# A change to a kernel

A Trainium2 kernel in Tile. Each change is traced through the code before it is run; then its result is given, and at the end why.

## The inputs

From the reference program:

~~~python
D_MODEL = 1024
BATCH = 1
SEQ = 256
DEPTH = 2
CHUNK = 64
HG_HEADS = 4
HG_DK = 128
HG_W = HG_HEADS * HG_DK
RET_HEADS = 4
RET_DK = 128
RET_DV = 256
RET_QK = RET_HEADS * RET_DK
RET_V = RET_HEADS * RET_DV
ML_HEADS = 4
ML_DK = 128
ML_DV = 256
ML_QK = ML_HEADS * ML_DK
ML_V = ML_HEADS * ML_DV
CONV_W = 4
D_FF = 4 * D_MODEL
EPS = 1e-6
GATE_CAP = 15.0
ROPE_BASE = 10000.0
N_EVEN = (DEPTH + 1) // 2
N_ODD = DEPTH // 2
EVEN_IN = 4 * HG_W + 2 * RET_QK + 2 * RET_V
EVEN_OUT = HG_W + RET_V
ODD_IN = 2 * ML_QK + 2 * ML_V + 2 * ML_HEADS
DEPTH_2 = 1
N_HEADS_ATTN = 8
HEAD_DIM = 64
ATTN_WIDTH = N_HEADS_ATTN * HEAD_DIM
MOBA_BLOCK = 256
MOBA_TOPK = 3
Q_CHUNK = 32
ROPE_THETA = 500000.0
ROT_DIM = HEAD_DIM // 4
CONV_WIDTH = 512
CONV_K = 3
N_BRANCH = 2
IN_COLS = 3 * ATTN_WIDTH + 3 * CONV_WIDTH + N_BRANCH * D_MODEL
N_GROUPS = 4
EXPERTS_PER_GROUP = 8
N_EXPERTS = N_GROUPS * EXPERTS_PER_GROUP
TOPK_IN_GROUP = 2
D_EXPERT = 512
MOE_BLOCK = 128
N_MOD = 6
def setup_inputs(seed=0):
    out = dict(first_inputs(seed))
    for name, value in second_inputs(seed + 1).items():
        if name != "x":
            out[name + "_2"] = value
    return out
def setup_inputs(seed=0):
    import zlib
    import numpy as np
    out = dict(_drawn_inputs(seed))
    spreads = {}
    factors = {'hg_lower_bound': 2.865,
     'od_conv_b': 6.742,
     'b_ada_2': 5.265,
     'g_norm1_2': 8.0,
     'g_norm2_2': 35.877,
     'g_q_2': 64.0,
     'g_k_2': 64.0,
     'conv_b_2': 64.0,
     'b_rg_2': 64.0,
     'b_re_2': 64.0,
     'w_pa_2': 3.709}
    for name, (base, spread) in spreads.items():
        noise = np.random.default_rng([zlib.crc32(name.encode()), seed]).standard_normal(out[name].shape)
        drawn = base * np.exp(spread * noise) if base else spread * noise
        out[name] = __import__('jax').numpy.asarray(drawn.astype(out[name].dtype))
    for name, factor in factors.items():
        out[name] = (out[name] * factor).astype(out[name].dtype)
    return out
~~~

## The kernel

This version passes the check below. Parts that the changes do not touch are left out, as marked.

~~~python
from collections import deque
from contextlib import ExitStack
import numpy as np
import concourse.bass as bass
import concourse.tile as tile
from concourse import mybir
from concourse._compat import with_exitstack
F32 = mybir.dt.float32
F32R = mybir.dt.float32r
U8 = mybir.dt.uint8
BF16 = mybir.dt.bfloat16
I32 = mybir.dt.int32
AF = mybir.ActivationFunctionType
ALU = mybir.AluOpType
AX = mybir.AxisListType
PSUM = bass.MemoryType.PSUM
P = 128
EPS = 1e-6
NEG = -1e30
RA = 7
RC = 3
NB = 18
# ... lines 23 to 29 stand in the diff
    nc = tc.nc
    V, S, G, T = nc.vector, nc.scalar, nc.gpsimd, nc.tensor
    cp = ctx.enter_context(tc.tile_pool(name="cp", bufs=1))
    ps = ctx.enter_context(tc.tile_pool(name="ps", bufs=4, space=PSUM))
    smp = ctx.enter_context(tc.tile_pool(name="smp", bufs=24))
    ring = ctx.enter_context(tc.tile_pool(name="ring", bufs=RA))
    keep = ctx.enter_context(tc.tile_pool(name="keep", bufs=8))
    blk = ctx.enter_context(tc.tile_pool(name="blk", bufs=NB))
    b2 = ctx.enter_context(tc.tile_pool(name="b2", bufs=1, side="right"))
    whl_ctx = ctx.enter_context(ExitStack())
    whl = whl_ctx.enter_context(tc.tile_pool(name="whl", bufs=8, side="right"))
    def dump(name, ap):
        if dbg is not None and name in dbg:
            nc.sync.dma_start(dbg[name], ap)
    def b4(name, shape=(P, 1024), dt=F32):
        return blk.tile(list(shape), dt, tag="b", name=name)
    def k4(name, shape=(P, 1024), dt=F32):
        return keep.tile(list(shape), dt, tag="k", name=name)
    def small(name, n=16):
        t = smp.tile([P, 16], F32, tag="s", name=name)
        return t[:, :n]
    def psm(name, shape=(P, 512)):
        return ps.tile(list(shape), F32, tag="sm", name=name)
    def pmm(name, shape=(P, 1024)):
        return ps.tile(list(shape), F32, tag="mm", name=name, bufs=2)
    bg = deque()
# ... lines 56 to 58 left out
    def step(n):
        k = 0
        while k < n and k < len(bg):
            try:
                next(bg[k])
                k += 1
            except StopIteration:
                del bg[k]
    def drain():
        while bg:
            tick()
    def load_unit(src, u):
        raw = ring.tile([P, 4, 512], F32, tag="w", name="raw")
        nc.sync.dma_start(raw, src[u])
        return raw
# ... lines 74 to 82 left out
    def mm(o, l, r, start, stop):
        T.matmul(o, l, r, start=start, stop=stop, skip_group_check=True)
    def dense_a(src, units, xh, xl, name, ticks=1):
        pp = [psm(name + "0", (P, 2, 256)), psm(name + "1", (P, 2, 256))]
        n = len(units)
        for kb, u in enumerate(units):
            raw = load_unit(src, u)
            for k in range(4):
                wh, wl = split(raw, k)
                first, last = kb == 0 and k == 0, kb == n - 1 and k == 3
                for ft in range(4):
                    o, w = pp[ft // 2][:, ft % 2, :], wh[:, ft * P:(ft + 1) * P]
                    mm(o, w, xh[kb][:, k, :], first and ft % 2 == 0, False)
                    mm(o, w, xl[kb][:, k, :], False, False)
                for ft in range(4):
                    mm(pp[ft // 2][:, ft % 2, :], wl[:, ft * P:(ft + 1) * P], xh[kb][:, k, :], False, last)
                if k % 2 == 1:
                    tick(ticks)
        return pp
    def prod_b(o, xh, xl, c, wh, wl, first, last):
        mm(o, xh[:, c], wh, first, False)
        mm(o, xl[:, c], wh, False, False)
        mm(o, xh[:, c], wl, False, last)
    def dense_b(src, units, xh, xl, name=None, outs=None, first=True, last=True, ticks=1, rep=1):
        if outs is None:
            outs = [psm(name + "0"), psm(name + "1")]
        n = len(units)
        for kb, u in enumerate(units):
            raw = load_unit(src, u)
            for k in range(4):
                wh, wl = split(raw, k)
                f = first and kb == 0 and k == 0
                e = last and kb == n - 1 and k == 3
                for tt in range(2):
                    c = slice(tt * P, tt * P + P)
                    prod_b(outs[tt], xh[kb][:, k, :], xl[kb][:, k, :], c, wh, wl, f, e)
                if k % 2 == 1:
                    tick(ticks, rep)
        return outs
    def dense_first(src, units, xh, xl, name, between, raws=None, ws=()):
        outs = [psm(name + "0"), psm(name + "1")]
        ws = list(ws)
        for tt in range(2):
            c = slice(tt * P, tt * P + P)
            for kt in range(8):
                if kt == len(ws):
                    if kt % 4 == 0:
                        raw = raws[kt // 4] if raws else load_unit(src, units[kt // 4])
                    ws.append(split(raw, kt % 4))
                prod_b(outs[tt], xh[kt // 4][:, kt % 4, :], xl[kt // 4][:, kt % 4, :], c, *ws[kt], kt == 0, kt == 7)
# ... lines 133 to 141 stand in the diff
            raws = loaded[2 * kb:2 * kb + 2] if loaded else [load_unit(src, kb * 2), load_unit(src, kb * 2 + 1)]
            for nb in range(2):
                for k in ks:
                    wh, wl = split(raws[nb], k)
                    for tt in range(2):
                        c = slice(tt * P, tt * P + P)
                        prod_b(out(tt, nb), yh[kb][:, k, :], yl[kb][:, k, :], c, wh, wl,
                               first and kb == kbs[0] and k == 0, False)
                    if k % 2 == 1:
                        tick()
            if end:
                w = {(nb, k): split(raws[nb], k) for nb in range(2) for k in (2, 3)}
                for tt in range(2):
                    c = slice(tt * P, tt * P + P)
# ... lines 156 to 161 stand in the diff
        r = small(name + "r", n)
        G.tensor_tensor(r, v, mhalf[:, :n], op=ALU.pow)
        return r
    def rms_halves(pieces, keep=False):
        s = small("ss", 4)
        for i, p in enumerate(pieces):
            j = S.activation(junk, p, AF.Square, accum_out=s[:, i:i + 1])
            if keep:
                tc.keep_in_program_order(j)
        V.tensor_scalar(s[:, 2:3], s[:, 0:1], 1.0 / 1024, EPS, ALU.mult, ALU.add)
        V.scalar_tensor_tensor(s[:, 3:4], s[:, 1:2], 1.0 / 1024, s[:, 2:3], ALU.mult, ALU.add)
        r = small("rr", 1)
        G.tensor_tensor(r, s[:, 3:4], mhalf[:, :1], op=ALU.pow)
        return r
    def halves(t):
        return [t[:, 0:512], t[:, 512:1024]]
    def load_g(row):
        t = b4("gB")
        nc.sync.dma_start(t, row.partition_broadcast(P))
        return t
    def hilo(dst_h, dst_l, src):
        S.activation(dst_h, src, AF.Copy)
        V.tensor_sub(dst_l, src, dst_h.bitcast(F32))
    def xt_tiles(n, name, alloc=None):
        alloc = alloc or b4
        h, l = [], []
        for i in range(n):
            h.append(alloc(f"{name}h{i}", (P, 4, 256), F32R))
            l.append(alloc(f"{name}l{i}", (P, 4, 256), F32R))
        return h, l
    def trans_split(y, nk, tt, th, tl, kt0=0):
        for q in range(nk // 4):
            p = psm("tp", (P, 4, P))
            for j in range(4):
                T.transpose(p[:, j, :], y[:, (q * 4 + j) * P:(q * 4 + j + 1) * P], ident)
            c = slice(tt * P, tt * P + P)
            hilo(th[kt0 // 4 + q][:, :, c], tl[kt0 // 4 + q][:, :, c], p)
    def norm_g(x, gB, name, shiftB=None):
        xg = b4("xg")
# ... lines 201 to 216 left out
        for o, q, xx in zip(halves(xn), halves(t), halves(x)):
            V.scalar_tensor_tensor(o, q, r, xx, ALU.mult, ALU.add)
        return xn
    def gap(acc, x, gpost, gpre, name, fill, first, shiftB=None):
# ... lines 221 to 229 left out
        part = mod_end(p, fill)
# ... lines 231 to 233 left out
    def mlp(w1, w2, xh, xl, first, mid):
        acc = [pmm("acc0"), pmm("acc1")]
        def relu2(p, shape, pin=False):
# ... lines 237 to 243 left out
        def first_bg():
            sq = [relu2(p, (P, 512), True) for p in first]
            hh = b4("hh", (P, 4, 256), F32R)
# ... lines 247 to 255 left out
        for j in range(1, 8):
            pp = dense_a(w1, [2 * j, 2 * j + 1], xh, xl, "h")
            if j == 1:
                drain()
                prev = hs0
            hh = b4("hh", (P, 4, 256), F32R)
# ... lines 262 to 272 left out
    def norm_gate(o, nh, dv, name, extra=None):
        sq = b4(name + "sq", (P, nh * dv))
        S.activation(sq, o, AF.Square)
        ss = small(name + "ss", nh)
# ... lines 277 to 289 left out
    W = a["ev_w_in"]
    x = [k4("x0"), k4("x0")]
    raws = []
    for tt in range(2):
# ... lines 294 to 298 left out
    ident = packa[:, 0:P]
    hlb = packa[:, P:P + 12].rearrange("p (a h)->p a h", a=3)
    gcol = packa[:, P + 12:P + 20]
    mhalf = cp.tile([P, 16], F32, name="mhalf")
    junk = cp.tile([P, 512], BF16, name="junk")
    V.memset(mhalf, -0.5)
    xh, xl = xt_tiles(2, "x0")
# ... lines 306 to 327 left out
    for tt in range(2):
# ... lines 329 to 334 left out
    pk = {}
    at = 0
    for nm, n in PACK:
        pk[nm] = packg[:, at:at + n]
# ... lines 339 to 342 left out
    br = gr[:, 768:804]
    for o, src in ((ghg, "ev_hg_norm_g"), (gret, "ev_ret_norm_g"), (gml, "od_ml_norm_g"), (gr[:, 640:704], "g_q"),
                   (gr[:, 704:768], "g_k"), (br, "b_r")):
# ... lines 346 to 361 left out
    lb = b2.tile([P, 4], F32, name="lb")
# ... lines 363 to 390 left out
    drain()
# ... lines 392 to 397 left out
        for tt in range(2):
# ... lines 399 to 401 left out
        for tt in range(2):
# ... lines 403 to 449 left out
        for tt in range(2):
# ... lines 451 to 462 left out
    yh, yl = [], []
    bg.append(hgrn_bg())
    p = dense_b(W, [6, 7], xh, xl, "phg")
    for tt in range(2):
# ... lines 467 to 483 left out
    yh, yl = xt_tiles(3, "y0", k4)
# ... lines 485 to 487 left out
    def ret_bg():
        for i in range(2):
            for j in range(2):
                pb = slice(64 * j, 64 * j + 64)
# ... lines 492 to 500 left out
        for tt in range(2):
# ... lines 502 to 513 left out
    def gated(src, gate, func, g, nb, kt0):
        h = slice(nb * 512, nb * 512 + 512)
        for tt in range(2):
            S.activation(gate[tt], gate[tt], func)
            times_heads(gate[tt], g, 2)
        yield
        for tt in range(2):
            V.tensor_mul(src[tt][:, h], src[tt][:, h], gate[tt])
        yield
        for tt in range(2):
            trans_split(src[tt][:, h], 4, tt, yh, yl, kt0)
            yield
    bg.append(ret_bg())
    for nb in range(2):
        p = dense_b(W, [12 + 2 * nb, 13 + 2 * nb], xh, xl, "prv", ticks=2)
        for tt in range(2):
            S.activation(rv[tt][:, nb * 512:nb * 512 + 512], p[tt], AF.Copy)
    gpre = load_g(a["norm_g"][2:3, :])
    bg.append(ret_out())
    for nb in range(2):
        p = dense_b(W, [16 + 2 * nb, 17 + 2 * nb], xh, xl, "prg", ticks=2)
        gt = [b4("gt", (P, 512)), b4("gt", (P, 512))]
        for tt in range(2):
            S.activation(gt[tt], p[tt], AF.Copy)
        bg.append(gated(ry, gt, AF.Silu, gret, nb, 4 + 4 * nb))
    while len(bg) > 1:
        tick()
    acc = [pmm("acc0"), pmm("acc1")]
    dense_out(a["ev_w_out"], [0, 1], yh, yl, acc, True, False)
    drain()
    dense_out(a["ev_w_out"], [2], yh, yl, acc, False, True)
    scl = b2.tile([P, 8, 32], F32, name="scl")
    tc.keep_in_program_order(V.memset(scl, 0.0))
    tc.keep_in_program_order(S.activation(scl[:, :, 0], pk["c_col"], AF.Silu))
    iota1 = b2.tile([P, 32], F32, name="iota1")
    tc.keep_in_program_order(V.tensor_scalar_add(iota1, pk["iota"], 1.0))
    onesb = b2.tile([P, P], BF16, name="onesb")
    trib = b2.tile([P, P], BF16, name="trib")
# ... lines 552 to 557 stand in the diff
            for j in range(3):
                mm(p[32 * j:32 * j + 32, :], scl[:, kb * 4 + k, :], raws[j][:, k, :], kb == 0 and k == 0, False)
    def mod_end(p, nbs):
        for j, nb in enumerate(nbs):
            mm(p[32 * j:32 * j + 1, :], ident[0:12, nb:nb + 1], bada, False, True)
        part = b4("modp", (P, 512))
        S.activation(part[:96], p[:96], AF.Copy)
# ... lines 565 to 580 stand in the diff
    x, xh, xl, o = gap(acc, x, gpost, gpre, "x1", FILL[0], (a["w1_0"], [0, 1]))
    for tt in range(2):
        dump(f"x1_{tt}", x[tt])
    gg = []
    def mid(i):
        return lambda: gg.extend([load_g(a["norm_g"][i:i + 1, :]),
                                  load_g(a["norm_g"][i + 1:i + 2, :]) if i < 7 else None])
    acc = mlp(a["w1_0"], a["w2_0"], xh, xl, o, mid(3))
    wg = pk["wgate"].rearrange("p (k g)->p k g", k=8)
    wgh = k4("wgh", (P, 8, P), F32R)
    wgl = k4("wgl", (P, 8, P), F32R)
    G.memset(wgh.bitcast(F32), 0.0)
    G.memset(wgl.bitcast(F32), 0.0)
    for g in range(2):
        c, d = slice(32 * g, 32 * g + 4), slice(4 * g, 4 * g + 4)
        V.tensor_copy(wgh[:, :, c], wg[:, :, d])
        V.tensor_sub(wgl[:, :, c], wg[:, :, d], wgh[:, :, c].bitcast(F32))
    x, xh, xl, o = gap(acc, x, gg[0], gg[1], "x2", FILL[1], (a["od_w_in"], [4, 5]))
    rv = [b4("mv0"), b4("mv1")]
    for tt in range(2):
        S.activation(rv[tt][:, 0:512], o[tt], AF.Copy)
    for tt in range(2):
        dump(f"x2_{tt}", x[tt])
    W = a["od_w_in"]
    gb15 = b2.tile([4, 2], F32, name="gb15")
    tc.keep_in_program_order(V.tensor_scalar_mul(gb15, pk["gate_b"][0:4, :], 1.0 / 15.0))
    pg = psm("pg", (P, 512))
    n = 0
    for kt in range(8):
        h, l = xh[kt // 4][:, kt % 4, :], xl[kt // 4][:, kt % 4, :]
        for w, xx in ((wgh, h), (wgh, l), (wgl, h)):
            mm(pg[:, :256], w[:, kt, :], xx, n == 0, n == 23)
# ... lines 613 to 621 left out
    def wd_bg():
        V.tensor_scalar_mul(ig, ig, 15.0)
        S.activation(lf, lf, AF.Sigmoid, scale=15.0)
# ... lines 625 to 631 left out
        pc = psm("pc", (P, 4, 2, 4))
        for tt in range(2):
# ... lines 634 to 674 left out
    for i in range(2):
        pp = dense_a(W, [2 * i, 2 * i + 1], xh, xl, "pqk", 1 + i)
        src = b4("cvin", (P, 4, 256))
# ... lines 678 to 683 left out
        for tt in range(2):
# ... lines 685 to 701 left out
    for tt in range(2):
# ... lines 703 to 705 left out
    yh, yl = xt_tiles(2, "y1", k4)
    for nb in range(2):
        p = dense_b(W, [8 + 2 * nb, 9 + 2 * nb], xh, xl, "pog", rep=1 + nb)
        gt = [b4("gt", (P, 512)), b4("gt", (P, 512))]
        for tt in range(2):
# ... lines 711 to 714 left out
    acc = [pmm("acc0"), pmm("acc1")]
    dense_out(a["od_w_out"], [0], yh, yl, acc, True, False)
    drain()
    dense_out(a["od_w_out"], [1], yh, yl, acc, False, True)
    x, xh, xl, o = gap(acc, x, gg[0], gg[1], "x3", FILL[2], (a["w1_1"], [0, 1]))
    for tt in range(2):
        dump(f"x3_{tt}", x[tt])
    gg = []
    acc = mlp(a["w1_1"], a["w2_1"], xh, xl, o, mid(7))
    x, xh, xl, o = gap(acc, x, gg[0], modB[1], "x4", FILL[3], (a["w_in2"], [0, 1]), modB[0])
    for tt in range(2):
        dump(f"x4_{tt}", x[tt])
    cs8 = pk["cs8"].rearrange("p (a t i)->p a t i", a=2, t=2)
    cw2 = pk["conv_w2"].rearrange("p (f j)->p f j", f=4)
    cb2 = pk["conv_b2"]
    W = a["w_in2"]
    nat = []
    qkT = [b4("qT", (P, 4, 256)), b4("kT", (P, 4, 256))]
    yaT = {}
    def qk_bg(which):
        for tt in range(2):
            p = nat[which][:, tt, :]
            sq = b4("qsq", (P, 512))
            S.activation(sq, p, AF.Square)
            ss = small("qss", 8)
# ... lines 740 to 762 left out
    for which in range(3):
        p = dense_b(W, [2 * which, 2 * which + 1], xh, xl, "pqkv") if which else o
        n = b4("nat", (P, 2, 512))
        for tt in range(2):
# ... lines 767 to 771 left out
    def attn_bg():
# ... lines 773 to 775 left out
        for tt, hh in ((0, (0, 8)), (1, (0, 4)), (1, (4, 8))):
# ... lines 777 to 781 left out
            for h in range(*hh):
                pb = slice(64 * (h % 2), 64 * (h % 2) + 64)
# ... lines 784 to 786 left out
            if tt == 1:
                S.activation(st[:, :, 0:P], sp[:, :, 0:P], AF.Copy)
            V.tensor_add(st[:, :, ns - P:], sp[:, :, ns - P:], amask.unsqueeze(1).to_broadcast([P, nh, P]))
            m = small("am", nh)
            V.reduce_max(m, st, axis=AX.X)
            V.tensor_scalar_mul(m, m, -0.125)
            yield
            l = small("al", nh)
            for h in range(nh):
                S.activation(st[:, h, :], st[:, h, :], AF.Exp, bias=m[:, h:h + 1], scale=0.125,
                             accum_out=l[:, h:h + 1])
            V.reciprocal(l, l)
            V.tensor_mul(st, st, l.unsqueeze(2).to_broadcast([P, nh, ns]))
            yield
            for q in range(nh // 4):
                h0 = hh[0] + 4 * q
                for s in range(tt + 1):
                    pt = psm("apt", (P, 4, P))
                    for j in range(4):
                        T.transpose(pt[:, j, :], st[:, pos(h0 + j), s * P:s * P + P], ident)
                    if s == 0:
                        S.activation(pT[h0 // 4][:, :, tt * P:tt * P + P], pt, AF.Copy)
                    else:
                        S.activation(pT1[:, h0:h0 + 4, :], pt, AF.Copy)
                yield
        yaT["h"] = b4("yah", (P, 4, 256), F32R)
        yaT["l"] = b4("yal", (P, 4, 256), F32R)
        for i in range(2):
            o = psm("ao", (P, 2, 256))
            for pr in range(2):
                for j in range(2):
                    h = 4 * i + 2 * pr + j
                    pb = slice(64 * j, 64 * j + 64)
                    mm(o[pb, pr, :], av[:, 0, h * 64:h * 64 + 64], pT[h // 4][:, h % 4, :], pr == 0, False)
                    mm(o[pb, pr, P:], av[:, 1, h * 64:h * 64 + 64], pT1[:, h, :], False, True)
# ... lines 822 to 827 stand in the diff
        S.activation(xbS[:, 2 * i:2 * i + 2, :], pp[i], AF.Copy)
    pp = dense_a(W, [8, 9], xh, xl, "pcg")
    cv = b4("cv2", (P, 4, 256))
    for i in range(2):
        V.tensor_mul(xbS[:, 2 * i:2 * i + 2, :], pp[i], xbS[:, 2 * i:2 * i + 2, :])
    for f in range(4):
        S.activation(cv[:, f, :], xbS[:, f, :], AF.Identity, bias=cb2[:, f:f + 1], scale=cw2[:, f, 2:3])
        for d in range(1, 3):
            V.scalar_tensor_tensor(cv[:, f, d:], xbS[:, f, :256 - d], cw2[:, f, 2 - d:3 - d], cv[:, f, d:],
                                   ALU.mult, ALU.add)
    pp = dense_a(W, [10, 11], xh, xl, "pbg")
    ybh = b4("ybh", (P, 4, 256), F32R)
    ybl = b4("ybl", (P, 4, 256), F32R)
    for i in range(2):
        c = cv[:, 2 * i:2 * i + 2, :]
        V.tensor_mul(c, pp[i], c)
        hilo(ybh[:, 2 * i:2 * i + 2, :], ybl[:, 2 * i:2 * i + 2, :], c)
    gab = []
    for nb in range(4):
        pp = dense_a(W, [12 + 2 * nb, 13 + 2 * nb], xh, xl, "pgt")
        g = b4("gate2", (P, 4, 256))
        for i in range(2):
            S.activation(g[:, 2 * i:2 * i + 2, :], pp[i], AF.Sigmoid)
# ... lines 851 to 884 stand in the diff
            r = ring2[0].tile([P, 4, 512], F32, tag="w2", name="raw2")
        else:
# ... lines 887 to 948 stand in the diff
        t = rtile(name + "t", [m, n])
        V.tensor_tensor(t, v, mx.unsqueeze(2).to_broadcast([P, m, n]), ALU.is_equal)
        V.scalar_tensor_tensor(t, t, -64.0, iota[:, :n].unsqueeze(1).to_broadcast([P, m, n]), ALU.mult, ALU.add)
        i = rtile(name + "i", [m])
# ... lines 953 to 958 stand in the diff
    ohg, gm = first_max(lgg, 2, 4, "g")
    oh2, m2 = first_max(el2, 8, 8, "e2")
    gv = ohg.rearrange("p t g->p (t g)")
    gb = gv.unsqueeze(2).to_broadcast([P, 8, 8])
    o12 = rtile("o12", [8, 8])
    V.tensor_add(o12, oh1, oh2)
    asg = b2.tile([P, 2, 32], BF16, name="asg")
    V.tensor_mul(asg.rearrange("p t (g e)->p (t g) e", g=4), o12, gb)
    pp = psm("pos", (P, 3, 32))
    mm(pp[:, 0, :], trib, asg[:, 0, :], True, True)
    mm(pp[:, 1, :], onesb, asg[:, 0, :], False, False)
    mm(pp[:, 1, :], trib, asg[:, 1, :], False, True)
    place = b2.tile([P, 2, 32], F32, name="place")
    V.scalar_tensor_tensor(place, pp[:, 0:2, :], 1.0, asg, ALU.add, ALU.mult)
    ge = rtile("ge", [2, 4])
    gw = rtile("gw", [2])
    ew = rtile("ew", [2, 8])
    wgt = b2.tile([P, 2, 32], F32, name="wgt")
    def weights():
        V.tensor_sub(ge, lgg, gm.unsqueeze(2).to_broadcast([P, 2, 4]))
        S.activation(ge, ge, AF.Exp)
        V.tensor_sub(m2, m2, m1)
        S.activation(m2, m2, AF.Exp)
        V.reduce_sum(gw, ge, axis=AX.X)
        V.reciprocal(gw, gw)
        V.tensor_scalar_add(m1, m2, 1.0)
        V.reciprocal(m1, m1)
        V.tensor_mul(m1, m1, gv)
        for tt in range(2):
            V.tensor_scalar_mul(ew[:, 0, 4 * tt:4 * tt + 4], m1[:, 4 * tt:4 * tt + 4], gw[:, tt:tt + 1])
        V.tensor_mul(ew[:, 1, :], ew[:, 0, :], m2)
        V.tensor_mul(oh1, oh1, ew[:, 0, :].unsqueeze(2).to_broadcast([P, 8, 8]))
        V.tensor_mul(oh2, oh2, ew[:, 1, :].unsqueeze(2).to_broadcast([P, 8, 8]))
        V.tensor_add(wgt.rearrange("p t (g e)->p (t g) e", g=4), oh1, oh2)
    nri = b2.tile([P, 1], I32, name="nri")
    def count_rounds():
        mm(pp[:, 2, :], onesb, asg[:, 0, :], False, False)
        mm(pp[:, 2, :], onesb, asg[:, 1, :], False, True)
        cmax = rtile("cmax", [1])
        V.reduce_max(cmax, pp[:, 2, :], axis=AX.X)
        over = rtile("over", [7])
        V.tensor_tensor(over, thr, cmax.to_broadcast([P, 7]), ALU.is_lt)
        nrf = rtile("nrf", [1])
        V.reduce_sum(nrf, over, axis=AX.X)
        V.tensor_copy(nri, nrf)
# ... lines 1004 to 1028 stand in the diff
            r = early[k] if k < len(early) else load_exp(k, both)
# ... lines 1030 to 1036 stand in the diff
                if kt % 4 == 0:
                    gather(xg, sl, kt // 4)
                for dst in (h1, h3):
                    raw = nxt()
                    for j in range(4):
                        e = slice(32 * j, 32 * j + 32)
                        mm(dst[e, :], xg[:, kt, e], raw(j), kt == 0, kt == 7)
# ... lines 1044 to 1050 stand in the diff
                T.transpose(p[:, tt, :], sl[:, tt].rearrange("p e s->p (e s)"), ident)
            V.tensor_copy(swT, p)
            hid = gpl.tile([P, 512], F32, tag="hid", name="hid", bufs=1)
            S.activation(hid, h1, AF.Silu)
            V.tensor_mul(hid, hid, h3)
            p = psm("hTp", (P, 4, P))
            for j in range(4):
                T.transpose(p[:, j, :], hid[:, j * P:j * P + P], ident)
            hT = gpl.tile([P, 4, P], F32, tag="hT", name="hT", bufs=1)
            V.tensor_copy(hT, p)
            ys = k4("ys")
            for nb in range(2):
                y = psm("ye")
                for fc in range(4):
                    raw = nxt()
                    for j in range(4):
                        e = slice(32 * j, 32 * j + 32)
                        mm(y[e, :], hT[:, fc, e], raw(j), fc == 0, fc == 3)
                c = slice(nb * 512, nb * 512 + 512)
                V.tensor_mul(ys[:, c], y, modB[5][:, c])
                for tt in range(2):
                    mm(acc[tt][:, c], swT[:, tt, :], ys[:, c], g == 0, g == 7)
        for nb in range(2):
            c = slice(nb * 512, nb * 512 + 512)
            for tt in range(2):
                V.tensor_add(x[tt][:, c], x[tt][:, c], acc[tt][:, c])
                nc.sync.dma_start(out[tt * P:(tt + 1) * P, c], x[tt][:, c])
    gpl = ctx.enter_context(tc.tile_pool(name="gpl", bufs=2, side="right"))
    moe_pass([pmm("eacc0"), pmm("eacc1")], early)
    rounds = nc.values_load(nri[0:1, 0:1], min_val=0, max_val=7)
    with tc.For_i(0, rounds, 1):
        V.tensor_scalar_add(place, place, -32.0)
        moe_pass([pmm("eacc0"), pmm("eacc1")], None)
def units(w, kmajor=False):
    k, n = w.shape
    w = w.reshape(k // 512, 4, P, n // 512, 512)
    w = w.transpose((0, 3, 2, 1, 4) if kmajor else (3, 0, 2, 1, 4))
    return np.ascontiguousarray(w).reshape(-1, P, 4, 512)
def layout(inputs):
# ... lines 1090 to 1092 left out
    o["x"] = i["x"].reshape(256, 1024)
    o["norm_g"] = i["norm_g"].reshape(8, 1024)
    hlb = i["hg_lower_bound"].reshape(3, 4, P).transpose(2, 0, 1).reshape(P, 12)
    o["packa"] = np.concatenate([np.eye(P, dtype=f32), hlb, i["norm_g"].reshape(8, 8, P)[0].T], axis=1)
    o["ev_hg_norm_g"] = i["ev_hg_norm_g"].reshape(1, P)
    o["ev_ret_norm_g"] = i["ev_ret_norm_g"].reshape(1, 256)
    w = i["ev_w_in"][0]
    hq, hf, hi, hg = (w[:, j * 512:(j + 1) * 512] for j in range(4))
    rq, rk = w[:, 2048:2560], w[:, 2560:3072]
    rv, rg = w[:, 3072:4096], w[:, 4096:5120]
    def rp(m):
        return m.reshape(1024, 2, 2, 2, 64).transpose(0, 3, 1, 2, 4).reshape(1024, 512)
    o["ev_w_in"] = units(np.concatenate([hf, hq, hi, hg, rp(rq), rp(rk), rv, rg], axis=1))
    o["ev_w_out"] = units(i["ev_w_out"][0], True)
    for l in range(2):
        o["w1_%d" % l] = units(i["mlp_w1"][l])
        o["w2_%d" % l] = units(i["mlp_w2"][l], True)
    w = i["od_w_in"][0]
    o["od_w_in"] = units(w[:, :3072])
    g["wgate"] = np.ascontiguousarray(w[:, 3072:].reshape(8, P, 8).transpose(1, 0, 2))
    g["gate_b"] = np.concatenate([i["od_gate_b"][0].T, np.zeros((P - 4, 2), f32)])
    g["conv_w"] = np.ascontiguousarray(i["od_conv_w"][0].reshape(4, 8, P).transpose(2, 1, 0))
    g["conv_b"] = np.ascontiguousarray(i["od_conv_b"][0].reshape(8, P).T)
    o["od_ml_norm_g"] = i["od_ml_norm_g"].reshape(1, 256)
    o["od_w_out"] = units(i["od_w_out"][0], True)
    g["c_col"] = np.ascontiguousarray(i["c_2"].reshape(8, P).T)
# ... lines 1119 to 1125 stand in the diff
    o["g_k"] = i["g_k_2"].reshape(1, 64)
    g["conv_w2"] = np.ascontiguousarray(i["conv_w_2"][0].reshape(3, 4, P).transpose(2, 1, 0))
    g["conv_b2"] = np.ascontiguousarray(i["conv_b_2"][0].reshape(4, P).T)
    o["w_pa"] = units(i["w_pa_2"][0])
    o["w_pb"] = units(i["w_pb_2"][0])
    o["w_o"] = units(i["w_o_2"][0], True)
    wr = np.concatenate([i["w_rg_2"][0], i["w_re_2"][0]], axis=1)
    g["w_r"] = np.ascontiguousarray(wr.reshape(8, P, 36).transpose(1, 0, 2))
    o["b_r"] = np.concatenate([i["b_rg_2"][0], i["b_re_2"][0]])[None]
    for k in ("1", "3"):
        w = i["w%s_2" % k][0].reshape(8, 4, 8, P, 512)
        o["w%se" % k] = np.ascontiguousarray(w.transpose(0, 2, 3, 1, 4)).reshape(64, P, 4, 512)
    w = i["w2_2"][0].reshape(8, 4, 4, P, 2, 512)
    o["w2e"] = np.ascontiguousarray(w.transpose(0, 4, 2, 3, 1, 5)).reshape(64, P, 4, 512)
    g["onesq"] = np.ones((P, P), f32)
    g["iota"] = np.ascontiguousarray(np.broadcast_to(np.arange(32, dtype=f32)[None], (P, 32)))
    g["thr"] = np.ascontiguousarray(np.broadcast_to(32 * np.arange(1, 8, dtype=f32)[None], (P, 7)))
    g["amask"] = np.where(np.arange(P)[None, :] > np.arange(P)[:, None], NEG, 0.0).astype(f32)
    inv8 = f32(500000.0) ** (-np.arange(0, 16, 2, dtype=f32) / f32(16))
    ang = (np.arange(256, dtype=f32)[:, None] * inv8[None, :]).reshape(2, P, 8).transpose(1, 0, 2)
    g["cs8"] = np.ascontiguousarray(np.stack([np.cos(ang), np.sin(ang)], axis=1))
    g["cap"] = np.where(np.arange(P)[:, None] > np.arange(P)[None, :], 1e30, 0.0).astype(f32)
    t = np.arange(256)
    o["scanm"] = np.ascontiguousarray(np.broadcast_to(
# ... lines 1150 to 1157 left out
    half = 64
    inv = f32(10000.0) ** (-np.arange(half, dtype=f32) / f32(half))
    ang = np.arange(256, dtype=f32)[None, :] * inv[:, None]
    o["cossin"] = np.ascontiguousarray(np.tile(np.stack([np.cos(ang), np.sin(ang)], axis=1), (2, 1, 1)))
    lg = np.log1p(-np.exp2(-5.0 - np.arange(4)))
    d = np.zeros((P, 4, 256))
    tt, ss = np.arange(256)[None, :], np.arange(P)[:, None]
# ... lines 1165 to 1183 left out
~~~

## The check

Each version is built for the chip and then run in the instruction-level simulator with its race detector on. The run must end, and the outputs must be finite and agree with the reference within bounds. A version can fail by a data race, a semaphore race, a deadlock, NaN or inf, wrong values, a read of memory that it has not written, or a refusal by the build. The simulator fills memory that was never written with NaN and refuses most reads of bytes that still belong to an earlier tile. Tile gives a tile its slot at its first write; tiles of one tag take their slots in the order in which the code first writes them, while other ready work may be reordered; a deadlock over slots is found when the kernel is built. The race detector takes semaphore waits and drains, with what follows from them, as order. Queue order serves between TensorE's matmuls and transposes, except in the row-tile case below; on another engine it does not order a compute instruction's write after an earlier compute instruction's read, whatever the distance. It also counts as data races, when nothing orders them, two engines on one PSUM bank and 32-partition quadrant, reads included; two matmuls from different row tiles of one tiling mode into one bank and quadrant; and two Pool instructions in which different Q7 cores both read or both write the same 16 partitions, the cores being counted from each operand's start partition. A wait on an engine's compute instruction covers its earlier compute instructions. Most reads of SBUF or PSUM bytes last written under another tensor's name are refused, padding included.

## Change 1, to the kernel above

~~~diff
--- before.py
+++ after.py
@@ -23,7 +23,7 @@
 PAUSE = 4
 PACKA = P + 20
 PACK = [("onesq", P), ("cap", P), ("amask", P), ("iota", 32), ("thr", 7), ("wgate", 64),
-        ("conv_w", 32), ("conv_b", 8), ("c_col", 8), ("cs8", 32), ("conv_w2", 12), ("conv_b2", 4), ("w_r", 288), ("gate_b", 2)]
+        ("conv_w", 32), ("conv_b", 8), ("c_col", 8), ("cs8", 32), ("conv_w2", 12), ("conv_b2", 4), ("w_r", 288), ("gate_b", 2), ("g2col", 8)]
 PACKG = sum(n for _, n in PACK)
 @with_exitstack
 def kernel_body(ctx: ExitStack, tc: tile.TileContext, a, out, dbg=None):
@@ -133,9 +133,9 @@
                 if tt == 0 and kt == 4:
                     between()
         return outs
-    def dense_out(src, kbs, yh, yl, acc, first, last, loaded=None):
+    def dense_out(src, kbs, yh, yl, acc, first, last, loaded=None, done=None):
         def out(tt, nb):
-            return acc[tt][:, nb * 512:nb * 512 + 512]
+            return acc[tt][nb] if done else acc[tt][:, nb * 512:nb * 512 + 512]
         for kb in kbs:
             end = last and kb == kbs[-1]
             ks = range(2) if end else range(4)
@@ -156,6 +156,8 @@
                     for nb in range(2):
                         for k in (2, 3):
                             prod_b(out(tt, nb), yh[kb][:, k, :], yl[kb][:, k, :], c, *w[nb, k], False, k == 3)
+                        if done:
+                            done(tt, nb)
     def rsqrt_mean(ss, n, d, name):
         v = small(name + "v", n)
         V.tensor_scalar(v, ss, 1.0 / d, EPS, ALU.mult, ALU.add)
@@ -552,6 +554,7 @@
     tc.keep_in_program_order(V.tensor_copy(onesb, onesq))
     tc.keep_in_program_order(V.tensor_scalar(trib, amask, 0.0, None, ALU.is_lt))
     modB = [None] * 6
+    mcol = b2.tile([P, 2, 8], F32, name="mcol")
     def mod_mm(p, nbs, kb):
         raws = [load_unit(a["w_ada"], nb * 2 + kb) for nb in nbs]
         for k in range(4):
@@ -565,16 +568,27 @@
         return part
     def mod_rows(part, nbs):
         yield
+        pc = None
         for j, nb in enumerate(nbs):
             which, half = nb // 2, nb % 2
+            if which in (3, 4):
+                if pc is None:
+                    pc = psm("mcol", (P, 4, 96))
+                    for i in range(4):
+                        T.transpose(pc[:, i, :], part[:96, i * P:i * P + P], ident[:96, :96])
+                o = mcol[:, which - 3, 4 * half:4 * half + 4]
+                if which == 3:
+                    V.tensor_copy(o, pc[:, :, 32 * j])
+                else:
+                    V.scalar_tensor_tensor(o, pc[:, :, 32 * j], 1.0, pk["g2col"][:, 4 * half:4 * half + 4], ALU.add, ALU.mult)
+                continue
             if half == 0:
                 modB[which] = (b4 if which < 2 else k4)("modB")
             o = modB[which][:, half * 512:half * 512 + 512]
             tc.keep_in_program_order(G.partition_broadcast(o, part[32 * j:32 * j + 1, :]))
-            if which in (1, 4):
+            if which == 1:
                 g = b4("modg", (P, 512))
-                nc.sync.dma_start(g, a["g_norm%d" % (1 if which == 1 else 2)][:, half * 512:half * 512 + 512]
-                                  .partition_broadcast(P))
+                nc.sync.dma_start(g, a["g_norm1"][:, half * 512:half * 512 + 512].partition_broadcast(P))
                 tc.keep_in_program_order(V.scalar_tensor_tensor(o, o, 1.0, g, ALU.add, ALU.mult))
             yield
     FILL = [[0, 1, 2], [3, 4, 5], [6, 7, 8], [9, 10, 11]]
@@ -822,6 +836,24 @@
             hilo(yaT["h"][:, 2 * i:2 * i + 2, :], yaT["l"][:, 2 * i:2 * i + 2, :], o)
             yield
     bg.append(attn_bg())
+    scratch = [k4("scratch"), 0]
+    def rtile(name, shape):
+        n = int(np.prod(shape))
+        t = scratch[0][:, scratch[1]:scratch[1] + n]
+        scratch[1] += n
+        return t.rearrange("p (a b)->p a b", a=shape[0]) if len(shape) == 2 else t
+    sh2, sc2 = mcol[:, 0, :], mcol[:, 1, :]
+    wr = pk["w_r"].rearrange("p (k n)->p k n", k=8)
+    wrs = rtile("wrs", [8, 36])
+    lbias = rtile("lbias", [36])
+    def router_bg():
+        V.tensor_mul(wrs, wr, sc2.unsqueeze(2).to_broadcast([P, 8, 36]))
+        p = psm("lb", (P, 36))
+        for kt in range(8):
+            mm(p, sh2[:, kt:kt + 1].to_broadcast([P, P]), wr[:, kt, :], kt == 0, kt == 7)
+        yield
+        V.tensor_add(lbias, p, br)
+    bg.append(router_bg())
     xbS = b4("xbS", (P, 4, 256))
     pp = dense_a(W, [6, 7], xh, xl, "pxb")
     for i in range(2):
@@ -851,34 +883,23 @@
         gab.append(g)
     drain()
     mh, ml = xt_tiles(2, "mg")
-    for nb in range(2):
-        pa = dense_a(a["w_pa"], [nb], [yaT["h"]], [yaT["l"]], "ppa")
-        for i in range(2):
-            g = gab[nb][:, 2 * i:2 * i + 2, :]
-            V.tensor_mul(g, pa[i], g)
-        pb = dense_a(a["w_pb"], [nb], [ybh], [ybl], "ppb")
-        for i in range(2):
-            g = gab[2 + nb][:, 2 * i:2 * i + 2, :]
-            V.tensor_mul(g, pb[i], g)
-            V.tensor_add(g, g, gab[nb][:, 2 * i:2 * i + 2, :])
-            hilo(mh[nb][:, 2 * i:2 * i + 2, :], ml[nb][:, 2 * i:2 * i + 2, :], g)
-    acc = [pmm("acc0"), pmm("acc1")]
-    raws = [load_unit(a["w_o"], u) for u in range(4)]
     order = [(src, g * 8 + kt) for g in range(8) for kt in range(8) for src in ("w1e", "w3e")]
     order = [o for g in range(8) for o in order[16 * g:16 * g + 16] + [("w2e", 8 * g + i) for i in range(8)]]
-    NBU = NB // 2 - 1
+    NBU = NB // 2
     period = NBU + RA + RC
     ring2 = [None]
-    def load_half(src, u):
+    def load_half(src, u, alloc=b4):
         t = []
         for i in range(2):
-            r = b4("rawh", (P, 2, 512))
+            r = alloc("rawh", (P, 2, 512))
             nc.sync.dma_start(r, a[src][u][:, 2 * i:2 * i + 2, :])
             t.append(r)
         return lambda j: t[j // 2][:, j % 2, :]
     def load_exp(k, both):
         src, u = order[k]
-        k = k % period
+        if both and k == 0:
+            return load_half(src, u, k4)
+        k = (k - 1) % period
         if both and k < NBU:
             return load_half(src, u)
         if both and k >= NBU + RA:
@@ -887,62 +908,57 @@
             r = ring.tile([P, 4, 512], F32, tag="w", name="raw")
         nc.sync.dma_start(r, a[src][u])
         return lambda j: r[:, j, :]
-    early = [load_exp(k, True) for k in range(NBU)]
-    dense_out(a["w_o"], [0, 1], mh, ml, acc, True, True, raws)
-    early += [load_exp(k, True) for k in range(NBU, NBU + RA)]
+    early = [load_exp(k, True) for k in range(4)]
+    for nb in range(2):
+        pa = dense_a(a["w_pa"], [nb], [yaT["h"]], [yaT["l"]], "ppa")
+        early.append(load_exp(len(early), True))
+        for i in range(2):
+            g = gab[nb][:, 2 * i:2 * i + 2, :]
+            V.tensor_mul(g, pa[i], g)
+        pb = dense_a(a["w_pb"], [nb], [ybh], [ybl], "ppb")
+        early.append(load_exp(len(early), True))
+        for i in range(2):
+            g = gab[2 + nb][:, 2 * i:2 * i + 2, :]
+            V.tensor_mul(g, pb[i], g)
+            V.tensor_add(g, g, gab[nb][:, 2 * i:2 * i + 2, :])
+            hilo(mh[nb][:, 2 * i:2 * i + 2, :], ml[nb][:, 2 * i:2 * i + 2, :], g)
+    raws = [load_unit(a["w_o"], u) for u in range(4)]
+    early += [load_exp(k, True) for k in range(len(early), 1 + NBU)]
+    iota = pk["iota"]
+    thr = pk["thr"]
+    lg = rtile("lg", [2, 36])
+    x5T = [b4("x5T", (P, 8, P)), b4("x5T", (P, 8, P))]
+    sq = [small("ss", 4), small("ss", 4)]
+    rs = small("rs", 2)
+    acc = [[psm("acc"), psm("acc")], [pmm("acc", (P, 512)), pmm("acc", (P, 512))]]
+    lp = []
+    def done(tt, nb):
+        c = slice(nb * 512, nb * 512 + 512)
+        xx, t, s = x[tt][:, c], k4("t5", (P, 512)), sq[tt]
+        V.tensor_mul(t, acc[tt][nb], modB[2][:, c])
+        V.tensor_add(xx, xx, t)
+        S.activation(junk, xx, AF.Square, accum_out=s[:, nb:nb + 1])
+        p = psm("tp", (P, 4, P))
+        for j in range(4):
+            T.transpose(p[:, j, :], xx[:, j * P:j * P + P], ident)
+        S.activation(x5T[tt][:, 4 * nb:4 * nb + 4, :], p, AF.Copy)
+        if nb == 0:
+            return
+        dump(f"x5_{tt}", x[tt])
+        V.tensor_scalar(s[:, 2:3], s[:, 0:1], 1.0 / 1024, EPS, ALU.mult, ALU.add)
+        V.scalar_tensor_tensor(s[:, 3:4], s[:, 1:2], 1.0 / 1024, s[:, 2:3], ALU.mult, ALU.add)
+        G.tensor_tensor(rs[:, tt:tt + 1], s[:, 3:4], mhalf[:, :1], op=ALU.pow)
+        if not lp:
+            lp.append(psm("lgp", (P, 2, 36)))
+        for kt in range(8):
+            mm(lp[0][:, tt, :], x5T[tt][:, kt, :], wrs[:, kt, :], tt == 0 and kt == 0, kt == 7)
+    dense_out(a["w_o"], [0, 1], mh, ml, acc, True, True, raws, done)
+    for tt in range(2):
+        V.scalar_tensor_tensor(lg[:, tt, :], lp[0][:, tt, :], rs[:, tt:tt + 1], lbias, ALU.mult, ALU.add)
+    early += [load_exp(k, True) for k in range(1 + NBU, 1 + NBU + RA)]
     whl_ctx.close()
     ring2[0] = ctx.enter_context(tc.tile_pool(name="ring2", bufs=RC, side="right"))
-    early += [load_exp(k, True) for k in range(NBU + RA, period)]
-    scratch = []
-    def rtile(name, shape, parts=P):
-        if not scratch:
-            scratch.extend([k4("scratch"), 0])
-        n = int(np.prod(shape))
-        t = scratch[0][:parts, scratch[1]:scratch[1] + n]
-        scratch[1] += n
-        return t.rearrange("p (a b)->p a b", a=shape[0]) if len(shape) == 2 else t
-    wr = pk["w_r"].rearrange("p (k n)->p k n", k=8)
-    iota = pk["iota"]
-    thr = pk["thr"]
-    h2, h2T = [], []
-    for tt in range(2):
-        s = small("ss", 4)
-        h = k4("h2")
-        xt = x[tt]
-        for i, (o, p, m, hh, sc2) in enumerate(zip(halves(xt), halves(acc[tt]), halves(modB[2]), halves(h),
-                                                   halves(modB[4]))):
-            V.tensor_mul(hh, p, m)
-            V.tensor_add(o, o, hh)
-            S.activation(psm("junk"), o, AF.Square, accum_out=s[:, i:i + 1])
-            G.tensor_mul(hh, o, sc2)
-        dump(f"x5_{tt}", xt)
-        V.tensor_scalar(s[:, 2:3], s[:, 0:1], 1.0 / 1024, EPS, ALU.mult, ALU.add)
-        V.scalar_tensor_tensor(s[:, 3:4], s[:, 1:2], 1.0 / 1024, s[:, 2:3], ALU.mult, ALU.add)
-        r = small("rr", 1)
-        G.tensor_tensor(r, s[:, 3:4], mhalf[:, :1], op=ALU.pow)
-        hT = b4("h2T", (P, 8, P))
-        for q, (hh, sh2) in enumerate(zip(halves(h), halves(modB[3]))):
-            V.scalar_tensor_tensor(hh, hh, r, sh2, ALU.mult, ALU.add)
-            p = psm("tp", (P, 4, P))
-            for j in range(4):
-                T.transpose(p[:, j, :], hh[:, j * P:(j + 1) * P], ident)
-            S.activation(hT[:, 4 * q:4 * q + 4, :], p, AF.Copy)
-        h2.append(h)
-        h2T.append(hT)
-        dump(f"h2_{tt}", h)
-    lgg = rtile("lgg", [2, 4])
-    lge = rtile("lge", [8, 8])
-    for tt in range(2):
-        pl = psm("lgp", (36, P))
-        for kt in range(8):
-            mm(pl, wr[:, kt, :], h2T[tt][:, kt, :], kt == 0, kt == 7)
-        lt = rtile("lt", [P], 36)
-        S.activation(lt, pl, AF.Copy)
-        pl = psm("lgt", (P, 36))
-        T.transpose(pl, lt, ident[0:36, 0:36])
-        V.tensor_add(lge[:, 4 * tt:4 * tt + 4, :], pl[:, 4:36].rearrange("p (g e)->p g e", g=4),
-                     br[:, 4:36].rearrange("p (g e)->p g e", g=4))
-        V.tensor_add(lgg[:, tt, :], pl[:, 0:4], br[:, 0:4])
+    early += [load_exp(k, True) for k in range(1 + NBU + RA, 1 + period)]
     def first_max(v, m, n, name):
         mx = rtile(name + "m", [m])
         V.reduce_max(mx, v, axis=AX.X)
@@ -953,6 +969,9 @@
         V.tensor_reduce(i, t, AX.X, ALU.min)
         V.tensor_tensor(t, t, i.unsqueeze(2).to_broadcast([P, m, n]), ALU.is_equal)
         return t, mx
+    lgg = lg[:, :, 0:4]
+    lge = rtile("lge", [8, 8])
+    V.tensor_copy(lge.rearrange("p (t g) e->p t (g e)", t=2), lg[:, :, 4:36])
     oh1, m1 = first_max(lge, 8, 8, "e1")
     el2 = rtile("el2", [8, 8])
     V.scalar_tensor_tensor(el2, oh1, NEG, lge, ALU.mult, ALU.add)
@@ -1004,25 +1023,29 @@
     def moe_pass(acc, early):
         both = early is not None
         early = early or []
-        def slots(g):
-            sl = gpl.tile([P, 2, 4, 32], F32, tag="sl", name="sl")
-            e = slice(4 * g, 4 * g + 4)
+        def slots(g, factor):
+            sl = gpl.tile([P, 8, 32], F32, tag="sl", name="sl")
+            slh = sl.rearrange("p (t e) s->p t e s", t=2)
             for tt in range(2):
-                V.tensor_tensor(sl[:, tt], iota1.unsqueeze(1).to_broadcast([P, 4, 32]),
-                                place[:, tt, e].unsqueeze(2).to_broadcast([P, 4, 32]), ALU.is_equal)
-            return sl
-        def slots_weighted(g, sl):
-            e = slice(4 * g, 4 * g + 4)
+                V.tensor_tensor(slh[:, tt], iota1.unsqueeze(1).to_broadcast([P, 4, 32]),
+                                place[:, tt, 4 * g:4 * g + 4].unsqueeze(2).to_broadcast([P, 4, 32]), ALU.is_equal)
             for tt in range(2):
-                V.tensor_mul(sl[:, tt], sl[:, tt], wgt[:, tt, e].unsqueeze(2).to_broadcast([P, 4, 32]))
+                f = factor(tt, slice(4 * g, 4 * g + 4))
+                V.tensor_mul(slh[:, tt], slh[:, tt], f.unsqueeze(2).to_broadcast([P, 4, 32]))
+            return slh
         def gather(xg, sl, q):
             p = psm("xgp", (P, 4, P))
             for j in range(4):
                 kt = 4 * q + j
                 for tt in range(2):
-                    mm(p[:, j, :], h2[tt][:, kt * P:kt * P + P],
+                    mm(p[:, j, :], x[tt][:, kt * P:kt * P + P],
                        sl[:, tt].rearrange("p e s->p (e s)"), j == 0 and tt == 0, tt == 1)
-            V.tensor_copy(xg[:, 4 * q:4 * q + 4, :], p)
+            for j in range(4):
+                kt = 4 * q + j
+                if j % 2:
+                    S.activation(xg[:, kt, :], p[:, j, :], AF.Identity, bias=sh2[:, kt:kt + 1], scale=sc2[:, kt:kt + 1])
+                else:
+                    V.tensor_scalar(xg[:, kt, :], p[:, j, :], sc2[:, kt:kt + 1], sh2[:, kt:kt + 1], ALU.mult, ALU.add)
         k = 0
         def nxt():
             nonlocal k
@@ -1030,7 +1053,7 @@
             k += 1
             return r
         for g in range(8):
-            sl = slots(g)
+            sl = slots(g, lambda tt, e: rs[:, tt:tt + 1].to_broadcast([P, 4]))
             xg = k4("xg", (P, 8, P))
             h1, h3 = psm("h1"), psm("h3")
             for kt in range(8):
@@ -1044,7 +1067,7 @@
             if both and g == 0:
                 weights()
                 count_rounds()
-            slots_weighted(g, sl)
+            sl = slots(g, lambda tt, e: wgt[:, tt, e])
             swT = gpl.tile([P, 2, P], F32, tag="swT", name="swT")
             p = psm("swp", (P, 2, P))
             for tt in range(2):
@@ -1119,7 +1142,7 @@
     o["w_ada"] = units(i["w_ada_2"][0])
     o["b_ada"] = i["b_ada_2"].reshape(12, 512)
     o["g_norm1"] = i["g_norm1_2"].reshape(1, 1024)
-    o["g_norm2"] = i["g_norm2_2"].reshape(1, 1024)
+    g["g2col"] = np.ascontiguousarray(i["g_norm2_2"].reshape(8, P).T)
     w = i["w_in_2"][0]
     o["w_in2"] = units(np.concatenate([w[:, :2048], w[:, 2560:3072], w[:, 2048:2560], w[:, 3072:]], axis=1))
     o["g_q"] = i["g_q_2"].reshape(1, 64)
~~~

### Trace

1. The diff, hunk by hunk.
 - `PACK` gains `g2col`, 8 columns, so `PACKG` grows by 8.
 - `dense_out` gets `done`; accumulators become `acc[tt][nb]` when it is set.
 - `mcol`, [P, 2, 8] in `b2`, is new.
 - `mod_rows`: for `which` 3 and 4, PE transposes into psm `mcol`, then writes to `mcol`; no `modB[3]`, `modB[4]` in tag "k".
 - `scratch`/`rtile` move up; `wrs`, `lbias` and `router_bg` are new (tags "k", "sm").
 - `NBU` goes from 8 to 9; expert unit 0 goes to tag "k"; the other indices shift by one.
 - Early loads are spread around the w_pa/w_pb loop; `x5T`, `done` and the new logits replace `h2`/`h2T` (tags "b", "k", "sm", "mm").
 - `lgg`/`lge` are taken from `lg`.
 - `slots` takes a factor; `gather` reads `x` and applies `sc2`/`sh2`.
 - `layout` writes `g2col` and drops `g_norm2`.

2. Modulation columns. `FILL[2]` = [6, 7, 8] gives `which` 3, 3, 4; `FILL[3]` = [9, 10, 11] gives 4, 5, 5. `part` holds rows 0, 32 and 64 meaningful out of 96, all 96 copied from `p[:96]`, which matmuls write because `scl` is 32 wide. Each transpose [96, 128] to [128, 96] fills `pc[:, i, :]`; 4 × 96 × 4 = 1536 bytes, one bank. Column `32 * j` is row nb, and block i of half h is feature tile 4h+i, matching `g2col`. VectorE takes one PSUM input, as the Trainium skill's PSUM page permits. The columns hold shift and (1 + scale) · g. This closes.

3. Router algebra. Formerly h2 = x5 · r · sc2 + sh2, so logits are r · (x5 @ (sc2 · wr)) + sh2 @ wr + b. `wrs` is the scaled weight, `lbias` the second part plus `br`, and `lg` combines them with `rs`. The lhsT `sh2[:, kt:kt + 1].to_broadcast([P, P])` has step 0 in the free dimension and gives the same row on every partition. The formula matches.

4. In `lp[0]`, `start` is set only for `tt == 0 and kt == 0`; the first matmul for tt = 1 finds clear bits at columns 36 to 71 and overwrites. Both groups have full rows, so the page's first idiom for two groups in one bank applies. In `gather` the start is likewise only at `j == 0 and tt == 0`. These close.

5. Tag "k", `bufs=8`. Live near the first `done`: two `x`, `modB[2]`, `modB[5]`, `scratch`, two `rawh` of unit 0, one `t5`: 8, if both `x` tiles are in "k" (the lines inside `gap` are left out). The `t5` tiles turn over as each add finishes. Later `xg` takes a freed slot, and unit 0's two slots come free at kt = 0. No cycle is visible in this tag.

6. Tag "b", `bufs=NB` = 18, before the w_pa loop. `early = [load_exp(k, True) for k in range(4)]`: k = 0 goes through `k4`; k = 1, 2, 3 become 0, 1, 2 after `k = (k - 1) % period`, with period 9 + 7 + 3 = 19, all below `NBU`. Each `load_half` makes two "b" tiles: 6. Live beside them: `yaT` 2, `ybh`/`ybl` 2, `gab` 4, so 14. The trip nb = 0 adds units 4 and 5: 18. Then `mh[0]` and `ml[0]` need two. Does that lock? The add for i = 1 can run and free `gab[0]`; `ml[0]` cannot rely on `gab[2]`, which is read by the subtraction that writes `ml[0]`. The nb = 1 w_pa product is independent of `mh[0]`, and its last matmuls release both `yaT` tiles. With ready work reordered, two slots appear. No unavoidable cycle is shown here.

7. Tag "b" after that loop. Trip nb = 1 adds units 6 and 7. Then `early += [load_exp(k, True) for k in range(len(early), 1 + NBU)]` runs over range(8, 10), that is units 8 and 9. For k = 9, (9 - 1) % 19 = 8 < 9, so it is also a half load in "b". Units 1 to 9 total 9 × 2 = 18 tiles, the whole pool. They wait for `gab`, `yb` and finally for `mh`/`ml`, which `dense_out` releases after its last matmuls.

8. Next in code order come `x5T = [b4("x5T", (P, 8, P)), b4("x5T", (P, 8, P))]`, first written in `done` by `S.activation(x5T[tt][:, 4 * nb:4 * nb + 4, :], p, AF.Copy)`. They carry tag "b" too, and their first writes come after those of all 18 `rawh` tiles. Can one `rawh` be released before `x5T[0]` is written? The earliest is unit 1, `order[1]` = ("w3e", 0). Its reader is `mm(dst[e, :], xg[:, kt, e], raw(j), ...)` for `h3` at g = 0.

9. Follow that reader backwards. `xg` comes from `gather`, whose `sl` is made in `slots` from `place`; `place` reads `asg`, which comes from `oh1`, `oh2` and `ohg`; these come from `lg`; `lg` reads `lp[0]`; the matmuls for `lp[0]` take `x5T[tt][:, kt, :]` as stationary operand. So releasing any of the 18 tiles needs `x5T`, and `x5T[0]` needs a released tile. Unit 0 in tag "k" cannot lend a slot to "b".

10. Could reordering avoid this? Writing `x5T` before unit 9 would help, but first writes within a tag keep code order, and the load of unit 9 stands before `dense_out`. The replaced code had `NBU` = 8, hence 16 `rawh` plus two `h2T` = 18, which fits exactly and confirms the count. Now 19 tiles, the 18 `rawh` and one `x5T`, must be live together in 18 slots.

11. Remaining places. In `moe_pass` the closing `V.tensor_add(x[tt][:, c], x[tt][:, c], acc[tt][:, c])` changes `x`, while `gather` now reads `x` instead of `h2`. When `rounds` is at least 1, the loop's passes gather x5 plus earlier expert output with the `rs` of x5: wrong values for overflow tokens. Whether `rounds` is positive depends on the data. Empty slots now hold `sh2` instead of zero, but their zero weight in `swT` removes them.

12. Weighing. The slot cycle in tag "b" is independent of data and of schedule, and slots are settled when the kernel is built, so it is met before any value. The altered `x` in later rounds comes second and is conditional. The forecast is a deadlock found by the build: `x5T` waits for a `rawh` slot whose reader waits for `x5T`.

Verdict before the run: it deadlocks (chance of passing: 3 in 100).

### Result

The version deadlocked.

~~~text
DeadlockException: Deadlock detected!
Tile x5T_8866 (needed by I-9026, InstActivation from kernel.py::944) is waiting for a slot of tag 'b' of pool 'blk' (bufs=18); all of that tag's slots are held by rawh_8530, rawh_8532, rawh_8534, rawh_8536, rawh_8538, rawh_8540, rawh_8610, rawh_8612, rawh_8684, rawh_8686, rawh_8764, rawh_8766, rawh_8838, rawh_8840, rawh_8858, rawh_8860, rawh_8862, rawh_8864.
Tile raw_9414 (needed by I-9415, InstDMACopy from kernel.py::909) is waiting for a slot of tag 'w' of pool 'ring' (bufs=7); all of that tag's slots are held by raw_9100, raw_9102, raw_9104, raw_9106, raw_9108, raw_9110, raw_9112.
Tile raw2_9469 (needed by I-9470, InstDMACopy from kernel.py::909) is waiting for a slot of tag 'w2' of pool 'ring2' (bufs=3); all of that tag's slots are held by raw2_9118, raw2_9120, raw2_9122.
If the tiles on a line above must be live at the same time, raise bufs= for their tag or give some of them another tag.
  line 1203, in kernel: with tile.TileContext(nc) as tc:
~~~

## Trying a fix

Steps 8 to 10 found it: `x5T_8866` waits in tag 'b' (bufs=18) behind eighteen `rawh` tiles, the nine half loads of `NBU`. Eight must hold, leaving two slots for `x5T`. Step 11's changed `x` needs its own result tiles before the loop.

~~~diff
--- before.py
+++ after.py
@@ -886,5 +886,5 @@
     order = [(src, g * 8 + kt) for g in range(8) for kt in range(8) for src in ("w1e", "w3e")]
     order = [o for g in range(8) for o in order[16 * g:16 * g + 16] + [("w2e", 8 * g + i) for i in range(8)]]
-    NBU = NB // 2
+    NBU = NB // 2 - 1
     period = NBU + RA + RC
     ring2 = [None]
@@ -1097,7 +1097,8 @@
             c = slice(nb * 512, nb * 512 + 512)
             for tt in range(2):
-                V.tensor_add(x[tt][:, c], x[tt][:, c], acc[tt][:, c])
-                nc.sync.dma_start(out[tt * P:(tt + 1) * P, c], x[tt][:, c])
+                V.tensor_add(xo[tt][:, c], (x if both else xo)[tt][:, c], acc[tt][:, c])
+                nc.sync.dma_start(out[tt * P:(tt + 1) * P, c], xo[tt][:, c])
     gpl = ctx.enter_context(tc.tile_pool(name="gpl", bufs=2, side="right"))
+    xo = [b4("xo"), b4("xo")]
     moe_pass([pmm("eacc0"), pmm("eacc1")], early)
     rounds = nc.values_load(nri[0:1, 0:1], min_val=0, max_val=7)
~~~

Sixteen `rawh` and two `x5T` fill 18 slots once `mh` and `ml` are released; the second half of `dense_out` does that without `x5T`. `xo` is first written after the first pass has used its half loads, so slots are free, and `x` stays intact for later rounds. No space is added. The remaining risk is a hidden fault in the new router or column code, above all a close expert choice decided differently by the reordered fp32 sums. Chance of passing: 80 in 100.

The patched version passed the check.

The run confirms that the cycle in tag "b" is gone and that the values agree; the patched version was not run on a chip. The patch cures the fault. It gives up the ninth early half load in tag "b": `early` holds 19 units instead of 20. A higher even `NB` alone would not help, since `NBU = NB // 2` grows with it; an `NB` of 20 with `NBU` held at 9 would leave `x5T` its two slots, if the space allows. The value of `rounds` is not printed, so the run does not show that the check needed the `xo` lines; by the code they can matter only when `rounds` is at least 1.

## Why change 1 failed

The deciding rule, that tiles of one tag take their slots in the order of their first writes, comes from the check's statement. Before the change one half load fewer in tag "b" left the two slots that `h2T` took; in change 1 the two tiles of unit 9 take these, and `x5T` finds none. The waits on tags "w" and "w2" likely only follow: those weights have readers behind the same chain.

On a chip. The build stops while the instructions are being ordered, so no program exists and nothing reaches a chip.

The trace in hindsight. Steps 7 to 10 decided it. The doubt of step 6, whether `mh` and `ml` find slots, is settled: the message lists neither as waiting, and the patched version builds.

Step 5 rested on left-out lines for the `x` tiles; the passing build shows that tag "k" has no cycle.

The overflow rounds of step 11 were not reached in the failing version, since the build stopped first. The patched version keeps `x` unchanged and sums into `xo`, so its later rounds gather from the same `x` as the first pass.

To carry over. When a prefetch count is raised in a shared slot tag, add the prefetched tiles to the later tiles of that tag that must be live together before the first prefetched tile can be released; the sum must fit `bufs`.
